# A change to a kernel

A Trainium2 kernel in Tile. Each change is traced through the code before it is run; then its result is given, and at the end why.

## The inputs

From the reference program:

~~~python
D_MODEL = 1024
BATCH = 1
SEQ = 1024
DEPTH = 1
PLE_DIM = 256
HEAD_DIM = 64
ATTN_WIDTH = D_MODEL // 2
ATTN_HEADS = ATTN_WIDTH // HEAD_DIM
SSM_WIDTH = D_MODEL - ATTN_WIDTH
SSM_GROUP = 16
SSM_GROUPS = SSM_WIDTH // SSM_GROUP
SSM_STATE = 64
MIX_WIDTH = ATTN_WIDTH + SSM_WIDTH
IN_WIDTH = 4 * ATTN_WIDTH + 2 * SSM_WIDTH
DILATED_CONFIGS = ((128, 1), (512, 4), (2048, 16))
BLOCK_Q = 128
EPS = 1e-6
DT_MIN = 1e-3
DT_MAX = 1e-1
kernel_name = "hymba_s5_longnet_hybrid"
_drawn_inputs = setup_inputs
def setup_inputs(seed: int = 0) -> dict:
    key = jax.random.key(seed)
    ks = jax.random.split(key, 24)
    f32 = jnp.float32
    nrm = lambda k, shape, scale: jax.random.normal(k, shape, f32) * scale
    x = nrm(ks[0], (BATCH, SEQ, D_MODEL), 1.0)
    p = nrm(ks[1], (DEPTH, BATCH, SEQ, PLE_DIM), 1.0)
    mix_norm = 1.0 + nrm(ks[2], (DEPTH, D_MODEL), 0.02)
    w_in = nrm(ks[3], (DEPTH, D_MODEL, IN_WIDTH), D_MODEL ** -0.5)
    q_norm = 1.0 + nrm(ks[4], (DEPTH, HEAD_DIM), 0.02)
    k_norm = 1.0 + nrm(ks[5], (DEPTH, HEAD_DIM), 0.02)
    n_idx = jnp.arange(SSM_STATE, dtype=f32)
    lambda_re = -0.5 + nrm(ks[6], (DEPTH, SSM_GROUPS, SSM_STATE), 0.01)
    lambda_im = math.pi * n_idx + nrm(ks[7], (DEPTH, SSM_GROUPS, SSM_STATE), 0.01)
    log_dt = jax.random.uniform(ks[8], (DEPTH, SSM_GROUPS), f32, math.log(DT_MIN), math.log(DT_MAX))
    b_re = nrm(ks[9], (DEPTH, SSM_GROUPS, SSM_STATE, SSM_GROUP), (2.0 * SSM_GROUP) ** -0.5)
    b_im = nrm(ks[10], (DEPTH, SSM_GROUPS, SSM_STATE, SSM_GROUP), (2.0 * SSM_GROUP) ** -0.5)
    c_re = nrm(ks[11], (DEPTH, SSM_GROUPS, SSM_GROUP, SSM_STATE), (2.0 * SSM_STATE) ** -0.5)
    c_im = nrm(ks[12], (DEPTH, SSM_GROUPS, SSM_GROUP, SSM_STATE), (2.0 * SSM_STATE) ** -0.5)
    d_skip = nrm(ks[13], (DEPTH, SSM_WIDTH), 1.0)
    w_glu = nrm(ks[14], (DEPTH, SSM_WIDTH, SSM_WIDTH), SSM_WIDTH ** -0.5)
    b_glu = nrm(ks[15], (DEPTH, SSM_WIDTH), 0.02)
    w_out = nrm(ks[16], (DEPTH, MIX_WIDTH, D_MODEL), MIX_WIDTH ** -0.5)
    ple_norm = 1.0 + nrm(ks[17], (DEPTH, D_MODEL), 0.02)
    w_ple_gate = nrm(ks[18], (DEPTH, D_MODEL, D_MODEL), D_MODEL ** -0.5)
    w_ple_proj = nrm(ks[19], (DEPTH, PLE_DIM, D_MODEL), PLE_DIM ** -0.5)
    return {"x": x, "p": p, "mix_norm": mix_norm, "w_in": w_in, "q_norm": q_norm,
            "k_norm": k_norm, "lambda_re": lambda_re, "lambda_im": lambda_im, "log_dt": log_dt,
            "b_re": b_re, "b_im": b_im, "c_re": c_re, "c_im": c_im, "d_skip": d_skip,
            "w_glu": w_glu, "b_glu": b_glu, "w_out": w_out, "ple_norm": ple_norm,
            "w_ple_gate": w_ple_gate, "w_ple_proj": w_ple_proj}
def setup_inputs(seed=0):
    import zlib
    import numpy as np
    out = dict(_drawn_inputs(seed))
    spreads = {}
    factors = {'mix_norm': 8.0,
     'q_norm': 8.0,
     'k_norm': 8.0,
     'lambda_re': 64.0,
     'lambda_im': 60.088,
     'log_dt': 60.4,
     'b_re': 64.0,
     'b_im': 64.0,
     'c_re': 64.0,
     'c_im': 64.0,
     'b_glu': 39.639,
     'ple_norm': 64.0,
     'p': 2.9,
     'w_ple_gate': 4.34,
     'w_ple_proj': 2.901}
    for name, (base, spread) in spreads.items():
        noise = np.random.default_rng([zlib.crc32(name.encode()), seed]).standard_normal(out[name].shape)
        drawn = base * np.exp(spread * noise) if base else spread * noise
        out[name] = __import__('jax').numpy.asarray(drawn.astype(out[name].dtype))
    for name, factor in factors.items():
        out[name] = (out[name] * factor).astype(out[name].dtype)
    return out
~~~

## The kernel

This version passes the check below. Parts that the changes do not touch are left out, as marked.

~~~python
import math
from contextlib import ExitStack
import numpy as np
import concourse.bass as bass
import concourse.tile as tile
from concourse import mybir
from concourse._compat import with_exitstack
F32 = mybir.dt.float32
F32R = mybir.dt.float32r
F16 = mybir.dt.float16
I32 = mybir.dt.int32
AF = mybir.ActivationFunctionType
OP = mybir.AluOpType
AX = mybir.AxisListType
BANKS = {"big": 2, "s": 3, "t": 2, "pv": 1}
PSUM = bass.MemoryType.PSUM
DRAM = bass.MemoryType.DRAM
AHEAD = 3000
WARM = 5
DT = 2
WQ = 1
XA = 1
MX = "S"
GL = "QV"
UE = "QV"
SB2 = "QQQQQQQV"
GA = 1
GB = ("big", "s", "big", "s")
LASTC = ((0, 512), (512, 768), (768, 1024))
YP = (1000, 1000)
SE = "VVVVVQVV"
XC = 512
RAW = (3, 2)
LE = "QQQQQQQQ"
HE = "VVVVVVVV"
EY = "QVQVQVQV"
LG = "QV"
LO = {"s": "QV", "a": "QV"}
LP = {"s": 3000, "a": 3000}
EM = "VVVV"
EG = "QQQQ"
EA = "QQ"
ATT = 100
GS = (1, 1, 1, 1, 1, 0, 0, 0)
VS = (1, 1, 1, 1, 1, 1, 1, 1)
VB = ("big", "big", "t", "big", "big", "big", "big", "big")
QB = ("big", "s", "big", "s")
VG = ((0, 1), (2,), (3,), (4,), (5,), (6,), (7,))
OS = (2,) * 8 + (3,) * 8
PB = {"prb": (2, 2), "hl": (2, 2), "pt": (3, 2)}
SB = (2, 1, 1, 1, 4, 4, 4, 6)
P = 128
S = 1024
D = 1024
KT = 8
NB = 8
H = 8
G = 32
EPS = 1e-6
MAGIC = 12582912.0
PIO2 = (1.5703125, 4.837512969970703125e-4, 7.54978995489188216e-8)
LN2 = (0.693359375, -2.12194440e-4)
EXPC = (1.9875691500e-4, 1.3981999507e-3, 8.3334519073e-3, 4.1665795894e-2, 1.6666665459e-1, 5.0000001201e-1)
SINC = (-1.9515295891e-4, 8.3321608736e-3, -1.6666654611e-1)
COSC = (2.443315711809948e-5, -1.388731625493765e-3, 4.166664568298827e-2)
@with_exitstack
def hybrid_layer(ctx: ExitStack, tc: tile.TileContext, a: dict, dbg=None):
    nc = tc.nc
    V, A, Q, T = nc.vector, nc.scalar, nc.gpsimd, nc.tensor
    E = {"Q": Q, "V": V}
    cp = ctx.enter_context(tc.tile_pool(name="cp", bufs=1))
    ps = ctx.enter_context(tc.tile_pool(name="ps", bufs=2, space=PSUM))
    dr = ctx.enter_context(tc.tile_pool(name="dr", bufs=1, space=DRAM))
    def bank(tag, name, shape=(P, 512)):
        return ps.tile(list(shape), F32, tag=tag, name=name, bufs=BANKS[tag])
    def const(name, shape, src):
        t = cp.tile(list(shape), F32, name=name)
        nc.sync.dma_start(t, src)
        return t
    def bcast_rows(ap, n):
        return ap.unsqueeze(0).to_broadcast([P, n])
    u_s = dr.tile([4, 8, P, P], F32, name="u_s")
    k_s = dr.tile([512, 240], F32, name="k_s")
    sg_s = dr.tile([512, S], F32, name="sg_s")
    sa_s = dr.tile([512, S], F32, name="sa_s")
    yg_s = dr.tile([512, S], F32, name="yg_s")
    h_s = dr.tile([D, S], F32, name="h_s")
    def mm3(o, lh, ll, rh, rl, first, last):
        T.matmul(o, lh, rh, start=first, stop=False)
        T.matmul(o, lh, rl, start=False, stop=False)
        T.matmul(o, ll, rh, start=False, stop=last)
    def rsqrt(pool, v, shape, tag, steps=3):
        y = pool.tile(list(shape), I32, tag=tag + "y", name=tag + "y")
        t = pool.tile(list(shape), F32, tag=tag + "t", name=tag + "t")
        V.tensor_scalar(y, v.bitcast(I32), 1, None, op0=OP.logical_shift_right)
        V.tensor_scalar(y, y, -1.0, float(0x5F3759DF), op0=OP.mult, op1=OP.add)
        f = y.bitcast(F32)
        for _ in range(steps):
            V.tensor_tensor(t, f, f, op=OP.mult)
            V.scalar_tensor_tensor(t, t, -0.5, v, op0=OP.mult, op1=OP.mult)
            V.scalar_tensor_tensor(f, t, 1.5, f, op0=OP.add, op1=OP.mult)
        return f
    ident = cp.tile([P, P], F32, name="ident")
    wp = ctx.enter_context(tc.tile_pool(name="wp", bufs=4, side="right"))
    rp = ctx.enter_context(tc.tile_pool(name="rp", bufs=2, side="right"))
    ph1 = ExitStack()
    rawp = [ph1.enter_context(tc.tile_pool(name="raw1", bufs=RAW[0], side="right"))]
    xp = ph1.enter_context(tc.tile_pool(name="xp", bufs=1, side="right"))
    mixn = xp.tile([P, KT], F32, name="mixn")
    MQ = {"Q": Q, "A": A, "S": nc.sync}
    ones = cp.tile([P, 1], F32, name="ones")
    warm = cp.tile([P, 1], F32, name="warm")
    with tc.high_priority(offset=2 * AHEAD):
        V.memset(ones, 1.0)
        A.activation(warm, ones, AF.Square)
        MQ[MX].dma_start(mixn, a["mix_norm"])
        wt_ = bank("t", "warm", (P, 256))
        for _ in range(WARM):
            T.matmul(wt_, ones.to_broadcast([P, P]), ones.to_broadcast([P, 256]), start=True, stop=True)
    sp = ExitStack()
    s1 = sp.enter_context(tc.tile_pool(name="s1", bufs=1))
    wbp = sp.enter_context(tc.tile_pool(name="wbp", bufs=2))
    def load_w(pool, src, k, c0, tagp="w", gain=None, nbuf=8, norm=None, lo="QV", pri=AHEAD):
        with tc.high_priority(offset=pri):
            return load_w_(pool, src, k, c0, tagp, gain, nbuf, norm, lo)
    def load_w_(pool, src, k, c0, tagp, gain, nbuf, norm, lo_on):
        raw = rawp[0].tile([P, 512], F32, tag="wr", name=f"{tagp}r{k}_{c0}")
        nc.sync.dma_start(raw, src[k * P:(k + 1) * P, c0:c0 + 512])
        th, tl = ("pg", "pg") if tagp == "pg" else (tagp + "h", tagp + "l")
        hi = pool.tile([P, 512], F32R, tag=th, name=f"{tagp}h{k}_{c0}", bufs=nbuf)
        lo = pool.tile([P, 512], F32R, tag=tl, name=f"{tagp}l{k}_{c0}", bufs=nbuf)
        if norm is not None:
            A.activation(ev(f"fro{k}"), raw, AF.Square, scale=mixn[:, k:k + 1], accum_out=norm)
        if gain is None:
            A.activation(hi, raw, AF.Copy)
            E[lo_on[k % len(lo_on)]].tensor_tensor(lo, raw, hi.bitcast(F32), op=OP.subtract)
        else:
            A.activation(hi, raw, AF.Copy, scale=gain)
            V.scalar_tensor_tensor(lo, raw, gain, hi.bitcast(F32), op0=OP.mult, op1=OP.subtract)
        return hi, lo
    xh = [xp.tile([P, S], F32R, name=f"xh{k}") for k in range(KT)]
    xl = [xp.tile([P, S], F32R, name=f"xl{k}") for k in range(KT)]
    rrp = ExitStack()
    rr = rrp.enter_context(tc.tile_pool(name="rr", bufs=1, side="right"))
    rrow = rr.tile([P, S], F32, name="rrow")
    xrp = ExitStack()
    xq = xrp.enter_context(tc.tile_pool(name="xq", bufs=1, side="right"))
    ss = xq.tile([P, S], F32, name="ss")
    col = cp.tile([P, 3 * NB], F32, name="col")
    rcol, rsq_, vcol = col[:, 0:NB], col[:, NB:2 * NB], col[:, 2 * NB:3 * NB]
    def stats(ss, name, out_col, out_row):
        t = bank("t", name + "c", (P, NB))
        for b in range(NB):
            T.matmul(t[:, b:b + 1], ss[:, b * P:(b + 1) * P], ones, start=True, stop=True)
        V.tensor_scalar(vcol, t, 1.0 / D, EPS, op0=OP.mult, op1=OP.add)
        r = rsqrt(cp, vcol, [P, NB], "rs")
        V.tensor_copy(out_col, r)
        for n in range(2):
# ... lines 159 to 165 left out
    for k in range(KT):
        xr = xq.tile([P, S], F32, tag="xr", name=f"xr{k}", bufs=4)
        with tc.high_priority(offset=AHEAD):
            nc.sync.dma_start(xr[:, 0:XC], a["x"][k * P:(k + 1) * P, 0:XC])
        wu.append(load_w(wp, a["w_in"], k, 2048))
        if XC < S:
            with tc.high_priority(offset=AHEAD):
                nc.sync.dma_start(xr[:, XC:], a["x"][k * P:(k + 1) * P, XC:])
        if k == 0:
            nc.sync.dma_start(ident, a["ident"])
        for n in range(2):
            c = slice(n * 512, (n + 1) * 512)
            with tc.high_priority(offset=AHEAD if k < XA else 0):
                A.activation(xh[k][:, c], xr[:, c], AF.Copy, scale=mixn[:, k:k + 1])
                V.scalar_tensor_tensor(xl[k][:, c], xr[:, c], mixn[:, k:k + 1], xh[k].bitcast(F32)[:, c],
                                       op0=OP.mult, op1=OP.subtract)
        for j in range(6):
# ... lines 183 to 186 left out
        if k == 0:
            A.activation(ss, xr, AF.Square)
        else:
            A.activation(xr, xr, AF.Square)
            (Q if k % 2 else V).tensor_tensor(ss, ss, xr, op=OP.add)
    uraw = [xq.tile([P, S], F32, tag="xr", name=f"uraw{f}", bufs=4) for f in range(4)]
    with tc.high_priority(offset=AHEAD):
        for j in range(6):
            A.activation(uraw[j // 2][:, (j % 2) * 512:(j % 2 + 1) * 512], acc[j], AF.Copy)
    acc = [bank("big", f"u{j}") for j in (6, 7)]
    for k in range(KT):
        for n in range(2):
            mm3(acc[n], wu[k][0][:, 3 * P:], wu[k][1][:, 3 * P:], xh[k][:, n * 512:(n + 1) * 512],
                xl[k][:, n * 512:(n + 1) * 512], k == 0, k == KT - 1)
    with tc.high_priority(offset=AHEAD):
        for n in range(2):
            A.activation(uraw[3][:, n * 512:(n + 1) * 512], acc[n], AF.Copy)
    with tc.high_priority(offset=AHEAD):
        stats(ss, "st1", rcol, rrow)
        V.tensor_tensor(rsq_, rcol, rcol, op=OP.mult)
    def p16(name):
        return s1.tile([P, G, 16], F32, tag="p16", name=name, bufs=7)
    def par(name, shape, src):
        t = p16(name) if len(shape) == 3 else s1.tile(list(shape), F32, name=name)
        for hf in range(2):
            nc.sync.dma_start(t[hf * 64:(hf + 1) * 64], src)
        return t
    lre = par("lre", [P, G], a["lambda_re"])
    lim = par("lim", [P, G], a["lambda_im"])
    ldt = s1.tile([P, G], F32, name="ldt")
# ... lines 217 to 221 left out
    dsk = s1.tile([P, 4], F32, name="dsk")
    nc.sync.dma_start(dsk, a["d_skip"])
    eye16 = s1.tile([P, 16], F32, name="eye16")
    nc.sync.dma_start(eye16, a["eye16"])
    sgn = s1.tile([P, 1], F32, name="sgn")
# ... lines 227 to 229 left out
    def tmp(shape=(P, G), dt=F32, tag=None, bufs=12):
        cnt[0] += 1
        return s1.tile(list(shape), dt, tag=tag or "tmp", name=f"tmp{cnt[0]}", bufs=bufs)
    def named(n, shape=(P, G)):
        return s1.tile(list(shape), F32, name=n)
    def tt(o, x, y, op):
        V.tensor_tensor(o, x, y, op=op)
        return o
    def ts(o, x, s, op, s2_=None, op2=None):
        if op2 is None:
            V.tensor_scalar(o, x, s, None, op0=op)
        else:
            V.tensor_scalar(o, x, s, s2_, op0=op, op1=op2)
        return o
    def stt(o, x, s, y, op, op2):
        V.scalar_tensor_tensor(o, x, s, y, op0=op, op1=op2)
        return o
    def exp_exact(o, x):
# ... lines 248 to 250 left out
        ts(kf, kf, MAGIC, OP.subtract)
        r = stt(tmp(), kf, -LN2[0], xc, OP.mult, OP.add)
        stt(r, kf, -LN2[1], r, OP.mult, OP.add)
        q = ts(tmp(), r, EXPC[0], OP.mult)
        for c in EXPC[1:]:
            stt(q, q, c, r, OP.add, OP.mult)
        stt(q, q, 1.0, r, OP.add, OP.mult)
        ts(q, q, 1.0, OP.add)
        ki = tmp((P, G), I32, tag="tmpi", bufs=2)
# ... lines 260 to 268 left out
    ts(kf, kf, MAGIC, OP.subtract)
    r = stt(tmp(), kf, -PIO2[0], th, OP.mult, OP.add)
    stt(r, kf, -PIO2[1], r, OP.mult, OP.add)
    stt(r, kf, -PIO2[2], r, OP.mult, OP.add)
    z = tt(tmp(), r, r, OP.mult)
    sn = ts(tmp(), z, SINC[0], OP.mult, SINC[1], OP.add)
    tt(sn, sn, z, OP.mult)
    stt(sn, sn, SINC[2], z, OP.add, OP.mult)
    stt(sn, sn, 1.0, r, OP.add, OP.mult)
    cs = ts(tmp(), z, COSC[0], OP.mult, COSC[1], OP.add)
    tt(cs, cs, z, OP.mult)
    stt(cs, cs, COSC[2], z, OP.add, OP.mult)
    stt(cs, cs, -0.5, z, OP.add, OP.mult)
    ts(cs, cs, 1.0, OP.add)
    fl = ts(tmp(), kf, 0.25, OP.mult, -0.375, OP.add)
    ts(fl, fl, MAGIC, OP.add)
    ts(fl, fl, MAGIC, OP.subtract)
    qd = stt(tmp(), fl, -4.0, kf, OP.mult, OP.add)
    hh = ts(tmp(), qd, 2.0, OP.is_ge)
    od = stt(qd, hh, -2.0, qd, OP.mult, OP.add)
    ev = ts(tmp(), od, -1.0, OP.mult, 1.0, OP.add)
    ts(hh, hh, -2.0, OP.mult, 1.0, OP.add)
# ... lines 291 to 320 left out
    def bc(x, n):
        return x.unsqueeze(2).to_broadcast([P, G, n])
# ... lines 323 to 330 left out
    pa, pb = named("pa", (P, G, 9)), named("pb", (P, G, 9))
    for hf, (x0, y0) in enumerate(((1.0, 0.0), (0.0, -1.0))):
        hs = slice(hf * 64, hf * 64 + 64)
        V.memset(pa[hs, :, 0], x0)
# ... lines 335 to 398 left out
    def feat_tile(w, f, n, tag, name):
        o = bank(tag, name)
        c = slice(n * 512, (n + 1) * 512)
        for k in range(KT):
            mm3(o, w[k][0][:, f * P:(f + 1) * P], w[k][1][:, f * P:(f + 1) * P],
                xh[k][:, c], xl[k][:, c], k == 0, k == KT - 1)
        return o
    def ev(name, shape=(P, 512)):
        return rp.tile(list(shape), F32, tag="ev", name=name, bufs=4)
    def wa(name, shape, dt=F32):
        return rp.tile(list(shape), dt, tag="wa", name=name, bufs=2)
    def wb(name, shape, dt=F32):
        return wbp.tile(list(shape), dt, tag="wb", name=name, bufs=2)
    for f in range(4):
        ust = [ev(f"ust{f}{e}", (P, 4, P)) for e in range(2)]
        for n in range(2):
# ... lines 415 to 417 left out
            for e in range(2):
              with tc.high_priority(offset=AHEAD):
                E[UE[e]].tensor_tensor(ust[e][:, :, n * 64:(n + 1) * 64].rearrange("p c (b h) -> p c b h", b=4),
                                ov[:, e], rv[:, e], op=OP.mult)
# ... lines 422 to 424 left out
    s2 = sp.enter_context(tc.tile_pool(name="s2", bufs=2))
    kz = s1.tile([P, 240], F32, name="kz")
    bm = [s1.tile([P, 4, 64], F32, name=f"bm{j}") for j in range(2)]
# ... lines 428 to 430 left out
    def q4(name, shape=(P, 4, P), tag="tt", bufs=SB[7]):
        return s2.tile(list(shape), F32, tag=tag, name=name, bufs=bufs)
    def over_l(x, n):
        return x.unsqueeze(3).to_broadcast([P, 4, n, 16])
    def over_c(x, n):
        return x.unsqueeze(2).to_broadcast([P, 4, n, 16])
    def ssm_kernels(f):
        wt = s2.tile([P, 8, P], F32, tag="wt", name=f"wt{f}", bufs=SB[1])
# ... lines 439 to 441 left out
        for h2 in range(2):
# ... lines 443 to 465 left out
            gts.append(gt)
        stt(kz[:, 112:128], eye16, dsk[:, f:f + 1], kp[:, 0:16], OP.mult, OP.add)
        A.activation(kz[:, 128:240], kp[:, 16:P], AF.Copy)
        nc.sync.dma_start(k_s[fr], kz)
# ... lines 470 to 473 left out
    def ssm_inputs(f):
        ut = s2.tile([P, 8, P], F32, tag="ut", name=f"ut{f}", bufs=SB[0])
        nc.sync.dma_start(ut.rearrange("p g k -> p (g k)"), u_s[f].rearrange("j (c g) k -> (j c) (g k)", g=8))
        return ut
# ... lines 478 to 483 left out
        def hi_(x):
            return x[:, gs].unsqueeze(3).to_broadcast([P, 4, 8, 16])
        def lo_(x):
            return x[:, gs].unsqueeze(2).to_broadcast([P, 4, 8, 16])
        def v4(x):
            return x.rearrange("p g (a b) -> p g a b", b=16)
        w = q4("ew" + nm)
        Q.tensor_tensor(v4(ec), hi_(eac), lo_(ebc), op=OP.mult)
        E[SE[4]].tensor_tensor(v4(w), hi_(eas), lo_(ebs), op=OP.mult)
        E[SE[5]].tensor_tensor(ec, ec, w, op=OP.subtract)
        w = q4("ex" + nm)
        Q.tensor_tensor(v4(es), hi_(eas), lo_(ebc), op=OP.mult)
        E[SE[6]].tensor_tensor(v4(w), hi_(eac), lo_(ebs), op=OP.mult)
        E[SE[7]].tensor_tensor(es, es, w, op=OP.add)
# ... lines 498 to 522 left out
    def ssm_out(f, h2, xpv, ygt, cps, ut, wt):
        cpw, nm = cps[h2], f"_{f}{h2}"
        uth, wth = ut[:, 4 * h2:4 * h2 + 4], wt[:, 4 * h2:4 * h2 + 4]
        yp = bank("s", "yp" + nm)
        for j in range(4):
            o = yp[:, j * P:(j + 1) * P]
            T.matmul(o, uth[:, j, :], wth[:, j, :], start=True, stop=False)
            T.matmul(o, xpv[:, j, :], cpw[:, j, 1:9, :].rearrange("p l c -> p (l c)"), start=False, stop=True)
        for e in range(2):
            A.activation(ygt[e][:, :, 4 * h2:4 * h2 + 4, :].rearrange("p i g c -> p g i c"),
                         yp.rearrange("p (g i c) -> p g i c", g=4, i=8)[:, :, 4 * e:4 * e + 4], AF.Gelu)
    def ssm_store(f, ygt):
        fr = slice(f * P, (f + 1) * P)
        for e in range(2):
            yt = bank("t", f"yt{f}{e}")
            for c in range(4):
                T.transpose(yt[:, c * P:(c + 1) * P],
                            ygt[1 - e][:, 3 - c].rearrange("p g c -> p (g c)"), ident)
            yo = wb(f"yo{f}{e}", (P, 8, 4, 16))
            A.activation(yo.rearrange("p b c h -> p c b h"),
                         yt.rearrange("p (c b h) -> p c b h", c=4, b=8), AF.Copy)
            nc.sync.dma_start(
                yg_s[fr].rearrange("p (b c e h) -> p b c e h", b=8, c=4, e=2)[:, :, :, e, :], yo)
    ker, inp, xpv, ygt = {0: ssm_kernels(0)}, {0: ssm_inputs(0)}, {}, {}
    for i in range(9):
        f, h2 = divmod(i, 2)
        if i < 8:
            xpv[i] = ssm_scan(f, h2, *ker[f][:2], inp[f])
            if not h2 and f < 3:
                ker[f + 1], inp[f + 1] = ssm_kernels(f + 1), ssm_inputs(f + 1)
        if i:
            f, h2 = divmod(i - 1, 2)
            if not h2:
                ygt[f] = [wa(f"ygt{f}{e}", (P, 4, 8, 16)) for e in range(2)]
            ssm_out(f, h2, xpv[i - 1], ygt[f], ker[f][1], inp[f], ker[f][2])
            if h2:
                ssm_store(f, ygt[f])
    sp.close()
    for c0, dst in ((2560, sg_s), (1536, sa_s)):
        w = [load_w(wp, a["w_in"], k, c0, lo=GL) for k in range(KT)]
        for f in range(4):
            for n in range(2):
                o = feat_tile(w, f, n, "big", f"g{c0}{f}{n}")
                gt_ = ev(f"gate{c0}{f}{n}")
                with tc.high_priority(offset=AHEAD):
                    V.tensor_tensor(gt_, o, rrow[:, n * 512:(n + 1) * 512], op=OP.mult)
                    A.activation(gt_, gt_, AF.Silu)
# ... lines 570 to 572 left out
    def tok_tiles(w, bs, names, tag):
        os_ = [bank(tag, name) for name in names]
        for k in range(KT):
            for o, b in zip(os_, bs):
                c = slice(b * P, (b + 1) * P)
                mm3(o, xh[k][:, c], xl[k][:, c], w[k][0], w[k][1], k == 0, k == KT - 1)
        return os_
    at = kvp.enter_context(tc.tile_pool(name="at", bufs=1))
    ph2 = ExitStack()
    b2 = ph2.enter_context(tc.tile_pool(name="b2", bufs=2))
    b3, turn = [], {}
    def b2t(tag, name, shape, bufs, dt=F32):
        return b2.tile(list(shape), dt, tag=tag, name=name, bufs=bufs)
    def buf(tag, name, shape, dt=F32):
        turn[tag] = turn.get(tag, 0) + 1
        i = b3 and turn[tag] % sum(PB[tag]) >= PB[tag][0]
        return b3[0].tile(list(shape), dt, tag=tag, name=name, bufs=PB[tag][1]) if i else \
            b2t(tag, name, shape, PB[tag][0], dt)
    def halves(name):
        return buf("hl", name, (P, 10, P), F16)
    qh, ql, ks = (at.tile([P, H, S], F16, name=n) for n in ("qh", "ql", "ks"))
    gv = b2t("prb", "gv", (P, 64), PB["prb"][0])
    vc = at.tile([P, 4, H, 2, 64], F16, name="vc")
    gq, gk = ev("gq", (P, 64)), ev("gk", (P, 64))
    nc.sync.dma_start(gq, bcast_rows(a["q_norm"], 64))
    nc.sync.dma_start(gk, bcast_rows(a["k_norm"], 64))
    gc = cp.tile([P, 4], F32, name="gc")
    gm, lm, igm = gc[:, 0:1], gc[:, 1:2], gc[:, 2:3]
    stt(gv, gq, -0.125, gk, OP.mult, OP.mult)
    V.tensor_reduce(gm, gv, axis=AX.X, op=OP.max)
    V.tensor_reduce(lm, gv, axis=AX.X, op=OP.min)
    stt(gm, lm, -1.0, gm, OP.mult, OP.max)
    ts(gm, gm, 1.0, OP.max)
    V.reciprocal(igm, gm)
    ts(gv, gv, igm, OP.mult)
    mask = const("mask", [P, 4 * P + 7 * 32], a["mask"])
    ts(mask, mask, igm, OP.mult, -1.0, OP.mult)
    def per_head(x):
        return x.unsqueeze(2).to_broadcast([P, 8, 64])
    for which, c0 in (("q", 0), ("k", 512)):
        w = [load_w(wp, a["w_in"], k, c0) for k in range(KT)]
        for bp in range(4):
            ms = rp.tile([P, 2, 8], F32, tag="ms", name=f"ms{which}{bp}")
            raws = []
            pair = (2 * bp, 2 * bp + 1)
            for b, o in zip(pair, tok_tiles(w, pair, [f"{which}{b}" for b in pair], QB[bp])):
                o = o.rearrange("p (h d) -> p h d", d=64)
                raw, sq = ev(f"raw{which}{b}", (P, 8, 64)), wa(f"sq{which}{b}", (P, 8, 64))
                with tc.high_priority(offset=100):
                    A.activation(sq, o, AF.Square)
                    if which == "q":
                        V.tensor_tensor(raw, o, gv.unsqueeze(1).to_broadcast([P, 8, 64]), op=OP.mult)
                    else:
                        A.activation(raw, o, AF.Copy)
                V.tensor_reduce(ms[:, b % 2], sq, axis=AX.X, op=OP.add)
                raws.append(raw)
            bs = slice(2 * bp, 2 * bp + 2)
            tt(ms, ms, rsq_[:, bs].unsqueeze(2).to_broadcast([P, 2, 8]), OP.mult)
            ts(ms, ms, 1.0 / 64, OP.mult, EPS, OP.add)
            rs = rsqrt(rp, ms, [P, 2, 8], "qs")
            tt(rs, rs, rcol[:, bs].unsqueeze(2).to_broadcast([P, 2, 8]), OP.mult)
            for b in (2 * bp, 2 * bp + 1):
                raw, c = raws[b % 2], slice(b * P, (b + 1) * P)
                Q.tensor_tensor(raw, raw, per_head(rs[:, b % 2]), op=OP.mult)
                if which == "q":
                    both = raw.unsqueeze(2).to_broadcast([P, 8, 2, 64])
                    hi, lo = (halves(f"{which}{n}{b}")[:, 0:8] for n in "hl")
                    hv, lv = (t_.rearrange("p h (u d) -> p h u d", u=2) for t_ in (hi, lo))
                    A.activation(hv, both, AF.Copy)
                    tt(lv, both, hv, OP.subtract)
                    nc.sync.dma_start(qh[:, :, c], hi, transpose=True)
                    nc.sync.dma_start(ql[:, :, c], lo, transpose=True)
                else:
                    hl = halves(f"{which}{b}")[:, 0:8]
                    A.activation(hl[:, :, 0:64], raw, AF.Copy)
                    tt(hl[:, :, 64:128], raw, hl[:, :, 0:64], OP.subtract)
                    nc.sync.dma_start(ks[:, :, c], hl, transpose=True)
    ma, ms_ = {}, {}
    def split(hi, lo, src, eng=Q):
        A.activation(hi, src, AF.Copy)
        eng.tensor_tensor(lo, src, hi.bitcast(F32), op=OP.subtract)
    def mdense(b, n):
        return mask[:, (3 - b) * P:(3 - b + n) * P]
    def mfar(b):
        return mask[:, 4 * P + (7 - b) * 32:4 * P + (7 - b) * 32 + P]
    dense_kb = {0: (0, 1), 1: (0, 2), 2: (0, 3), 3: (0, 4), 4: (3, 5), 5: (4, 6), 6: (4, 7), 7: (4, 8)}
    def far_scores(far, b, hd):
        for qq, st_ in ((qh, True), (ql, False)):
            for c in range(4):
                T.matmul(far[32 * c:32 * c + 32], qq[:, hd, b * P + 32 * c:b * P + 32 * c + 32],
                         ks[:, hd, 0:512].rearrange("p (b q) -> p b q", q=P)[:, :, 32 * c:32 * c + 32],
                         start=st_, stop=not st_, tile_position=(0, 32 * c))
    def attention():
        held = []
        def output(b):
            n, at_ = b // 4, atok.pop(b)
            gl = b3[0].tile([P, 4, P], F32, tag="ga", name=f"ga{b}", bufs=GA)
            nc.sync.dma_start(gl, sa_s.rearrange("(r p) t -> p r t", p=P)[:, :, b * P:(b + 1) * P])
            tp = bank("t", f"at{b}").rearrange("p (r t) -> p r t", t=P)
            for j in range(4):
                T.transpose(tp[:, j], at_[:, j], ident)
            tt(gl, tp, gl, OP.mult)
            if b % 4 == 0:
                ma[n] = quad(f"mah{n}"), quad(f"mal{n}")
            split(*(t_[:, b % 4] for t_ in ma[n]), gl.rearrange("p r t -> p (r t)"), E[EA[b % 2]])
        atok = {}
        for b in range(NB):
            k0, k1 = dense_kb[b]
            n, nf = k1 - k0, int(b >= 4)
            nt, m = n + nf, {0: 4, 1: 2}.get(b, 1)
            st = b2t("st", f"st{b}", (P, 24), 2)
            mx, mf, dn = (st[:, 8 * j:8 * j + 8] for j in range(3))
            pv = bank("pv", f"pv{b}").rearrange("p (h d) -> p h d", d=64)
            first = True
            def row_min(hd, out, sc, msk, init, acc_):
                V.tensor_tensor_reduce(out, sc, msk, gm, init, op0=OP.add, op1=OP.min, accum_out=acc_[:, hd:hd + 1])
            for h0 in range(0, H, m):
                pr_ = buf("prb", f"p{b}{h0}", (P, 5, P))
                sc = bank("s", f"sc{b}{h0}")
                if b == 7 and h0 % 4 == 0:
                    far7 = bank("t", f"far{b}{h0}")
                    for j in range(4):
                        far_scores(far7[:, j * P:(j + 1) * P], b, h0 + j)
                elif nf and b < 7:
                    far_scores(sc[:, n * P:nt * P], b, h0)
                for i in range(m):
                    for qq, st_ in ((qh, True), (ql, False)):
                        T.matmul(sc[:, i * n * P:(i + 1) * n * P], qq[:, h0 + i, b * P:(b + 1) * P],
                                 ks[:, h0 + i, k0 * P:k1 * P], start=st_, stop=not st_)
                if nf:
                    far = far7[:, h0 % 4 * P:(h0 % 4 + 1) * P] if b == 7 else sc[:, n * P:nt * P]
                    row_min(h0, pr_[:, 0], far, mfar(b), 3.3e38, mf)
                for i in range(m):
                    hc = slice(h0 + i, h0 + i + 1)
                    pb_ = pr_[:, i * nt:(i + 1) * nt]
                    row_min(h0 + i, pb_[:, nf:nt].rearrange("p a b -> p (a b)"), sc[:, i * n * P:(i + 1) * n * P],
                            mdense(n - 1, n), mf[:, hc] if nf else 3.3e38, mx)
                    A.activation(pb_, pb_, AF.Exp, bias=mx[:, hc], scale=-1.0, accum_out=dn[:, hc])
                na = m * nt
                hl = halves(f"hl{b}{h0}")
                V.tensor_copy(hl[:, 0:na], pr_[:, 0:na])
                E[LE[b]].tensor_tensor(hl[:, na:2 * na], pr_[:, 0:na], hl[:, 0:na], op=OP.subtract)
                pt = buf("pt", f"pt{b}{h0}", (P, 10, P), F16)
                nc.sync.dma_start(pt[:, 0:2 * na], hl[:, 0:2 * na], transpose=True)
                for i in range(m):
                    hd = h0 + i
                    end = hd == H - 1
                    for j in range(n):
                        for lp, lv in ((0, 0), (0, 1), (1, 0)):
                            T.matmul(pv[:, hd], pt[:, nf + i * nt + j + na * lp, :], vv[:, k0 + j, hd, lv, :],
                                     start=first, stop=end and not nf and j == n - 1 and lp == 1)
                            first = False
                    if nf:
                        for lp, lv in ((0, 0), (0, 1), (1, 0)):
                            for c in range(4):
                                T.matmul(pv[32 * c:32 * c + 32, hd], pt[:, na * lp, 32 * c:32 * c + 32],
                                         vc[:, c, hd, lv, :], start=False, stop=end and lp == 1,
                                         tile_position=(0, 32 * c))
                if h0 + m < H:
                    yield
            if b >= 2:
                for b_ in list(atok):
                    output(b_)
            V.reciprocal(dn, dn)
            ts(dn, dn, isv, OP.mult)
            atok[b] = wa(f"atok{b}", (P, 4, P))
            tt(atok[b].rearrange("p r (h d) -> p (r h) d", d=64), pv, dn.unsqueeze(2).to_broadcast([P, 8, 64]), OP.mult)
            if b >= 2:
                output(b)
            yield
    att = attention()
    def step(n):
        for _ in range(n):
            with tc.high_priority(offset=ATT):
                next(att, None)
    vv = at.tile([P, NB, H, 2, 64], F16, name="vv")
    sc_ = cp.tile([P, 12 + NB], F32, name="vscale")
    fro, sv, isv, rv = sc_[:, 0:8], sc_[:, 8:9], sc_[:, 9:10], sc_[:, 12:12 + NB]
    w = [load_w(wp, a["w_in"], k, 1024, norm=fro[:, k:k + 1]) for k in range(KT)]
    with tc.high_priority(offset=AHEAD):
        V.tensor_reduce(sc_[:, 10:11], fro, axis=AX.X, op=OP.add)
        fp = bank("t", "fp", (P, 1))
        T.matmul(fp, ones.to_broadcast([P, P]), sc_[:, 10:11], start=True, stop=True)
        V.tensor_copy(sc_[:, 11:12], fp)
        sr = rsqrt(cp, sc_[:, 11:12], [P, 1], "rs", 0)
        ts(sv, sr, 1024.0, OP.mult)
        V.reciprocal(isv, sv)
        ts(rv, rcol, sv, OP.mult)
    for g in VG:
      for b, o in zip(g, tok_tiles(w, g, [f"v{b}" for b in g], VB[g[0]])):
        if b == 4:
            for kb in range(4):
                for c in range(4):
                    nc.sync.dma_start(vc[32 * kb:32 * kb + 32, c], vv[32 * c:32 * c + 32, kb])
        with tc.high_priority(offset=AHEAD):
            o3 = o.rearrange("p (h d) -> p h d", d=64)
            A.activation(vv[:, b, :, 0, :], o3, AF.Copy, scale=rv[:, b:b + 1])
            stt(vv[:, b, :, 1, :], o3, rv[:, b:b + 1], vv[:, b, :, 0, :], OP.mult, OP.subtract)
        step(VS[g[-1]])
    ph1.close()
    rawp[0] = ctx.enter_context(tc.tile_pool(name="raw2", bufs=RAW[1], side="right"))
    mpx = ExitStack()
    mp = mpx.enter_context(tc.tile_pool(name="mp", bufs=6, side="right"))
    b3.append(ph2.enter_context(tc.tile_pool(name="b3", bufs=2, side="right")))
    def quad(name):
        return mp.tile([P, 4, 512], F32R, tag="mx", name=name, bufs=6)
    def ld(name):
        return ev(name)
    bg = cp.tile([P, 4], F32, name="bg")
    nc.sync.dma_start(bg, a["b_glu"])
    ts(bg, bg, 0.5, OP.mult)
    w = [load_w(wp, a["w_glu"], k, 0, lo=LG) for k in range(4)]
    yg = []
    for n in range(2):
        yg.append((quad(f"ygh{n}"), quad(f"ygl{n}")))
        for k in range(4):
            y = ld(f"yl{k}{n}")
            with tc.high_priority(offset=YP[n]):
                nc.sync.dma_start(y, yg_s[k * P:(k + 1) * P, n * 512:(n + 1) * 512])
                split(yg[n][0][:, k], yg[n][1][:, k], y, E[EY[4 * n + k]])
    for n in range(2):
        c = slice(n * 512, (n + 1) * 512)
        ms_[n] = quad(f"msh{n}"), quad(f"msl{n}")
        for f in range(4):
            o = bank("big", f"glu{f}{n}")
            for k in range(4):
                mm3(o, w[k][0][:, f * P:(f + 1) * P], w[k][1][:, f * P:(f + 1) * P], yg[n][0][:, k], yg[n][1][:, k],
                    k == 0, k == 3)
            y = ld(f"ym{f}{n}")
            nc.sync.dma_start(y, yg_s[f * P:(f + 1) * P, c])
            gl = ld(f"gm{f}{n}")
            nc.sync.dma_start(gl, sg_s[f * P:(f + 1) * P, c])
            E[EG[f]].tensor_tensor(y, y, gl, op=OP.mult)
            A.activation(gl, o, AF.Tanh, bias=bg[:, f:f + 1], scale=0.5)
            stt(y, gl, 1.0, y, OP.add, OP.mult)
            split(ms_[n][0][:, f], ms_[n][1][:, f], y, E[EM[f]])
            step(GS[4 * n + f])
    def out_proj(part, src, scale, done):
        w = {}
        for sec in range(2):
            for k in range(4):
                w[k, sec] = load_w(wp, a["w_out"], k + 4 * (part == "s"), sec * 512, lo=LO[part], pri=LP[part])
        for n in range(2):
            c = slice(n * 512, (n + 1) * 512)
            for f in range(KT):
                sec, fs = f // 4, slice(f % 4 * P, (f % 4 + 1) * P)
                xr = ev(f"xo{part}{f}{n}")
                nc.sync.dma_start(xr, src[f * P:(f + 1) * P, c])
                o = bank("big", f"o{part}{f}{n}")
                for k in range(4):
                    if part == "s":
                        oo, xs = o, (t_[:, k] for t_ in ms_[n])
                    else:
                        oo = o.rearrange("p (b t) -> p b t", t=P)
                        xs = (t_.rearrange("p b (r t) -> p b r t", t=P)[:, :, k] for t_ in ma[n])
                    mm3(oo, w[k, sec][0][:, fs], w[k, sec][1][:, fs], *xs, k == 0, k == 3)
                stt(xr, o, scale, xr, OP.mult, OP.add)
                done(f, n, c, xr)
                if part == "s":
                    step(OS[n * 8 + f])
    def spill(f, n, c, xr):
        nc.sync.dma_start(h_s[f * P:(f + 1) * P, c], xr)
    out_proj("s", a["x"], 0.5, spill)
    step(64)
    ph2.close()
    kvp.close()
    hp = ctx.enter_context(tc.tile_pool(name="hp", bufs=1))
    ssb = hp.tile([P, S], F32, name="ssb")
    plen = hp.tile([P, KT], F32, name="plen")
    nc.sync.dma_start(plen, a["ple_norm"])
    hh_ = [hp.tile([P, S], F32R, name=f"hh{k}") for k in range(KT)]
    hl_ = [hp.tile([P, S], F32R, name=f"hl{k}") for k in range(KT)]
    def finish(f, n, c, xr):
        A.activation(hh_[f][:, c], xr, AF.Copy)
        tt(hl_[f][:, c], xr, hh_[f].bitcast(F32)[:, c], OP.subtract)
        if f == 0:
            A.activation(ssb[:, c], xr, AF.Square)
        else:
            A.activation(xr, xr, AF.Square)
            E[SB2[f]].tensor_tensor(ssb[:, c], ssb[:, c], xr, op=OP.add)
    out_proj("a", h_s, 1.0, finish)
    rrow = hp.tile([P, S], F32, name="rrow2")
    mpx.close()
    ep = ctx.enter_context(tc.tile_pool(name="ep", bufs=24, side="right"))
    def page(name, dt=F32R):
        return ep.tile([P, 512], dt, tag="pg", name=name, bufs=24)
    stats(ssb, "st2", rcol, rrow)
    pp = {}
    for k in range(2):
        for n in range(2):
            pp[k, n] = page(f"ph{k}{n}"), page(f"pl{k}{n}")
            pr_ = ld(f"pr{k}{n}")
            nc.sync.dma_start(pr_, a["p"][k * P:(k + 1) * P, n * 512:(n + 1) * 512])
            split(*pp[k, n], pr_)
    for sec in range(2):
        w = [load_w(wp, a["w_ple_gate"], k, sec * 512, gain=plen[:, k:k + 1]) for k in range(KT)]
        wq = [load_w(ep, a["w_ple_proj"], k, sec * 512, "pg", nbuf=24) for k in range(2)]
        for fi in range(4):
            f = sec * 4 + fi
            fs = slice(fi * P, (fi + 1) * P)
            last = f == 7
            def proj():
                for n in range(2):
                    es.append(bank("t", f"pe{f}{n}"))
                    for k in range(2):
                        mm3(es[n], wq[k][0][:, fs], wq[k][1][:, fs], *pp[k, n], k == 0, k == 1)
            def gate(os_, cs):
                for k in range(KT):
                    for o, c in zip(os_, cs):
                        mm3(o[:, 0:c.stop - c.start], w[k][0][:, fs], w[k][1][:, fs], hh_[k][:, c], hl_[k][:, c],
                            k == 0, k == KT - 1)
            def store(o, c):
                n, d, m = c.start // 512, slice(c.start % 512, (c.stop - 1) % 512 + 1), c.stop - c.start
                hs, gt_ = (page(f"{x}{f}{c.start}", F32)[:, 0:m] for x in ("hs", "gg"))
                Q.tensor_tensor(hs, hh_[f].bitcast(F32)[:, c], hl_[f].bitcast(F32)[:, c], op=OP.add)
                tt(gt_, o[:, 0:m], rrow[:, c], OP.mult)
                A.activation(gt_, gt_, AF.Sigmoid)
                tt(gt_, es[n][:, d], gt_, OP.mult)
                (V if last else Q).tensor_tensor(gt_, gt_, hs, op=OP.add)
                nc.sync.dma_start(a["out"][f * P:(f + 1) * P, c], gt_)
            es = []
            if last:
                proj()
                for c in LASTC:
                    o = bank("big" if c[0] % 1024 == 0 else "s", f"gt{f}{c[0]}")
                    gate([o], [slice(*c)])
                    store(o, slice(*c))
            else:
                cs = [slice(0, 512), slice(512, S)]
                os_ = [bank(GB[fi], f"gt{f}{n}") for n in range(2)]
                gate(os_, cs)
                proj()
                for o, c in zip(os_, cs):
                    store(o, c)
def _tokens(x):
    f = x.shape[1]
    y = np.asarray(x).reshape(8, 16, 2, 4, f)[:, :, ::-1, ::-1, :]
    return np.ascontiguousarray(y.transpose(4, 0, 3, 2, 1).reshape(f, S))
def _untokens(y):
    f = y.shape[0]
    x = np.asarray(y).reshape(f, 8, 4, 2, 16).transpose(1, 4, 3, 2, 0)[:, :, ::-1, ::-1, :]
    return np.ascontiguousarray(x.reshape(S, f))
def _w_in_columns():
    n = np.arange(3072)
    n[2048:2560] = n[2048:2560].reshape(4, 8, 16).transpose(0, 2, 1).reshape(512)
    return n
def _mask():
# ... lines 920 to 923 left out
    def lnn(dl):
        n = ((dl >= 0) & (dl <= 128)).astype(int) + ((dl >= 0) & (dl % 4 == 0) & (dl <= 512)) \
            + ((dl >= 0) & (dl % 16 == 0) & (dl <= 2048))
        return np.where(n > 0, np.log(np.maximum(n, 1)), neg).astype(np.float32)
    m = np.zeros((P, 4 * P + 7 * 32), np.float32)
    for i, d in enumerate((3, 2, 1, 0)):
        m[:, i * P:(i + 1) * P] = lnn(off[:, None] + 128 * d - off[None, :])
    s = np.arange(32)
    e2, h2 = 1 - s // 16, s % 16
    for i, d in enumerate((7, 6, 5, 4, 3, 2, 1)):
        k = (8 * h2 + 4 * e2)[None, :] + c[:, None]
        m[:, 4 * P + i * 32:4 * P + (i + 1) * 32] = neg if d == 1 else lnn(off[:, None] + 128 * d - k)
    return m
def _layout(inputs):
    i = {k: np.asarray(v) for k, v in inputs.items()}
    c = np.ascontiguousarray
    def cols(v):
        return c(v.reshape(-1, P).T)
    return {
# ... lines 943 to 963 left out
        "eye16": c(np.tile(np.eye(16, dtype=np.float32), (8, 1))),
        "mask": _mask(),
    }
def kernel(**inputs):
# ... lines 968 to 971 left out
    for name, v in _layout(inputs).items():
        arrays[f"in_{name}"] = v
        aps[name] = nc.dram_tensor(f"in_{name}", v.shape, mybir.dt.from_np(v.dtype), kind="ExternalInput").ap()
    aps["out"] = nc.dram_tensor("out_t", (D, S), F32, kind="ExternalOutput").ap()
    with tile.TileContext(nc, schedule_with_timeline_sim=True) as tc:
        hybrid_layer(tc, aps)
    r = run_bass_kernel_spmd(nc, [arrays], core_ids=[0])
    return _untokens(r.results[0]["out_t"])[None]
~~~

## The check

Each version is built for the chip and then run in the instruction-level simulator with its race detector on. The run must end, and the outputs must be finite and agree with the reference within bounds. A version can fail by a data race, a semaphore race, a deadlock, NaN or inf, wrong values, a read of memory that it has not written, or a refusal by the build. The simulator fills memory that was never written with NaN and refuses most reads of bytes that still belong to an earlier tile. Tile gives a tile its slot at its first write; tiles of one tag take their slots in the order in which the code first writes them, while other ready work may be reordered; a deadlock over slots is found when the kernel is built.

## Change 1, to the kernel above

~~~diff
--- before.py
+++ after.py
@@ -27,6 +27,9 @@
 GA = 1
 GB = ("big", "s", "big", "s")
 LASTC = ((0, 512), (512, 768), (768, 1024))
+FP = 1000
+BO = (1, 2, 3, 7, 6, 5, 4, 0)
+NA = (1, 0)
 YP = (1000, 1000)
 SE = "VVVVVQVV"
 XC = 512
@@ -40,13 +43,13 @@
 EM = "VVVV"
 EG = "QQQQ"
 EA = "QQ"
-ATT = 100
-GS = (1, 1, 1, 1, 1, 0, 0, 0)
-VS = (1, 1, 1, 1, 1, 1, 1, 1)
+ATT = 300
+GS = (2, 2, 2, 2, 0, 0, 0, 0)
+VS = (0, 1, 1, 1, 2, 2, 2, 2)
 VB = ("big", "big", "t", "big", "big", "big", "big", "big")
 QB = ("big", "s", "big", "s")
 VG = ((0, 1), (2,), (3,), (4,), (5,), (6,), (7,))
-OS = (2,) * 8 + (3,) * 8
+OS = (2, 1, 1, 1, 1, 1, 1, 1) + (4,) * 8
 PB = {"prb": (2, 2), "hl": (2, 2), "pt": (3, 2)}
 SB = (2, 1, 1, 1, 4, 4, 4, 6)
 P = 128
@@ -672,11 +675,11 @@
             for j in range(4):
                 T.transpose(tp[:, j], at_[:, j], ident)
             tt(gl, tp, gl, OP.mult)
-            if b % 4 == 0:
+            if n not in ma:
                 ma[n] = quad(f"mah{n}"), quad(f"mal{n}")
             split(*(t_[:, b % 4] for t_ in ma[n]), gl.rearrange("p r t -> p (r t)"), E[EA[b % 2]])
         atok = {}
-        for b in range(NB):
+        for i_, b in enumerate(BO):
             k0, k1 = dense_kb[b]
             n, nf = k1 - k0, int(b >= 4)
             nt, m = n + nf, {0: 4, 1: 2}.get(b, 1)
@@ -730,14 +733,14 @@
                                          tile_position=(0, 32 * c))
                 if h0 + m < H:
                     yield
-            if b >= 2:
+            if i_ >= 2:
                 for b_ in list(atok):
                     output(b_)
             V.reciprocal(dn, dn)
             ts(dn, dn, isv, OP.mult)
             atok[b] = wa(f"atok{b}", (P, 4, P))
             tt(atok[b].rearrange("p r (h d) -> p (r h) d", d=64), pv, dn.unsqueeze(2).to_broadcast([P, 8, 64]), OP.mult)
-            if b >= 2:
+            if i_ >= 2:
                 output(b)
             yield
     att = attention()
@@ -799,25 +802,27 @@
                 mm3(o, w[k][0][:, f * P:(f + 1) * P], w[k][1][:, f * P:(f + 1) * P], yg[n][0][:, k], yg[n][1][:, k],
                     k == 0, k == 3)
             y = ld(f"ym{f}{n}")
-            nc.sync.dma_start(y, yg_s[f * P:(f + 1) * P, c])
             gl = ld(f"gm{f}{n}")
-            nc.sync.dma_start(gl, sg_s[f * P:(f + 1) * P, c])
-            E[EG[f]].tensor_tensor(y, y, gl, op=OP.mult)
-            A.activation(gl, o, AF.Tanh, bias=bg[:, f:f + 1], scale=0.5)
-            stt(y, gl, 1.0, y, OP.add, OP.mult)
-            split(ms_[n][0][:, f], ms_[n][1][:, f], y, E[EM[f]])
+            with tc.high_priority(offset=FP):
+                nc.sync.dma_start(y, yg_s[f * P:(f + 1) * P, c])
+                nc.sync.dma_start(gl, sg_s[f * P:(f + 1) * P, c])
+                E[EG[f]].tensor_tensor(y, y, gl, op=OP.mult)
+                A.activation(gl, o, AF.Tanh, bias=bg[:, f:f + 1], scale=0.5)
+                stt(y, gl, 1.0, y, OP.add, OP.mult)
+                split(ms_[n][0][:, f], ms_[n][1][:, f], y, E[EM[f]])
             step(GS[4 * n + f])
     def out_proj(part, src, scale, done):
         w = {}
         for sec in range(2):
             for k in range(4):
                 w[k, sec] = load_w(wp, a["w_out"], k + 4 * (part == "s"), sec * 512, lo=LO[part], pri=LP[part])
-        for n in range(2):
+        for i, n in enumerate((0, 1) if part == "s" else NA):
             c = slice(n * 512, (n + 1) * 512)
             for f in range(KT):
                 sec, fs = f // 4, slice(f % 4 * P, (f % 4 + 1) * P)
                 xr = ev(f"xo{part}{f}{n}")
-                nc.sync.dma_start(xr, src[f * P:(f + 1) * P, c])
+                with tc.high_priority(offset=FP):
+                  nc.sync.dma_start(xr, src[f * P:(f + 1) * P, c])
                 o = bank("big", f"o{part}{f}{n}")
                 for k in range(4):
                     if part == "s":
@@ -826,10 +831,11 @@
                         oo = o.rearrange("p (b t) -> p b t", t=P)
                         xs = (t_.rearrange("p b (r t) -> p b r t", t=P)[:, :, k] for t_ in ma[n])
                     mm3(oo, w[k, sec][0][:, fs], w[k, sec][1][:, fs], *xs, k == 0, k == 3)
-                stt(xr, o, scale, xr, OP.mult, OP.add)
-                done(f, n, c, xr)
+                with tc.high_priority(offset=FP):
+                    stt(xr, o, scale, xr, OP.mult, OP.add)
+                    done(f, n, c, xr)
                 if part == "s":
-                    step(OS[n * 8 + f])
+                    step(OS[i * 8 + f])
     def spill(f, n, c, xr):
         nc.sync.dma_start(h_s[f * P:(f + 1) * P, c], xr)
     out_proj("s", a["x"], 0.5, spill)
~~~

### Trace

1. Hunks in order.
- `FP`, `BO`, `NA`: one priority, a block order for `attention`, a half order for `out_proj("a")`.
- `ATT` 300; `GS`, `VS`, `OS`: how many generator steps are traced at each call site.
- `if n not in ma`: when the `mx` tiles `mah`/`mal` are made.
- `enumerate(BO)`, `i_ >= 2`: block order and deferral of `output`; tags `wa`, `ga`, `st`, banks `pv`, `s`, `t`, reads of `vv`, `vc`.
- GLU epilogue: `ld(gm)` moved ahead of the first DMA, body under priority `FP`; tag `ev`.
- `out_proj`: order `NA`, priorities, `OS[i * 8 + f]`.

2. Steps per block. `m` is 4 for b=0, 2 for b=1, else 1, so the blocks take 2, 4 and 8 steps. With `BO`:
- b1: steps 1–4
- b2: 5–12
- b3: 13–20
- b7: 21–28
- b6: 29–36
- b5: 37–44
- b4: 45–52
- b0: 53–54

The total is 54, as before (2+4+48). `output` first runs at `i_ == 2`, the end of b3, step 20: `output(1)`, `output(2)`, then `output(3)`. Later outputs come at 28, 36, 44, 52, 54.

3. V loop. `step(VS[g[-1]])` runs for g[-1] = 1..7: 1, 1, 1, 2, 2, 2, 2, cumulative 1, 2, 3, 5, 7, 9, 11. Is any `vv` block read before it is written?
- Step 1 follows group (0,1). b1 has `dense_kb` (0,2) and reads `vv[:, 0]`, `vv[:, 1]`, both written.
- Step 5 opens b2, range (0,3), after v4; `vv[:, 2]` was written two groups earlier.
- b3 (step 13) and b7 (step 21, `vv[:, 4:8]` and `vc`) come after the loop ends. `vc` is filled at `b == 4`.

Every read has an earlier writer.

4. Names bound late. `quad` and `b3[0]` exist only after `ph1.close()`; `output` needs both. The V loop stops at step 11, before step 20. `buf` tests `b3 and ...`, so an empty `b3` falls to `b2t`. `isv` is read at step 4, after `V.reciprocal(isv, sv)`. No name is missing.

5. GLU loop. `GS` gives cumulative 13, 15, 17, 19 in n=0, then 19 through n=1. No `output` falls here. `OS[0]` = 2 gives steps 20 and 21 after tile (n=0, f=0) of `out_proj("s")`. Seven single steps reach 28 at f=7. The n=1 half adds 4 per tile: 32, 36, 40, 44, 48, 52, 56 (past 54). `step(64)` then finds the generator finished; `next(att, None)` tolerates that.

6. Tag `mx`, 6 slots. Can a first write wait on a release that depends on it? First writes in code order:
- ygh0, ygl0, ygh1, ygl1, msh0, msl0 fill the six slots.
- msh1, msl1 need yg0 released; its last readers are the `glu{f}0` matmuls, which depend on nothing later.
- mah0, mal0 (step 20) need yg1 released; the `glu{f}1` matmuls are traced earlier and do not depend on attention.
- mah1, mal1 come at step 28, `output(7)`, since `7 // 4 = 1` is not yet in `ma`. Live tiles are ms0, ms1, ma0, so ms0 must be released. Its last reader is `mm3` for `os70` (f=7, n=0), traced just before `step(OS[7])`, which is exactly step 28.

The counts line up to the step. One more step earlier in `GS` or `OS` would have placed the write ahead of that matmul. As written, `mm3` of `os70` precedes it.

7. Tag `wa`, 2 slots. atok1 (step 4) and atok2 (step 12) hold both. Earlier `sq` and `ygt` tiles have their readers traced before. At step 20 the `for b_ in list(atok)` loop traces both outputs before `atok[3] = wa(...)` is written. From then on each `atok` is consumed at once. Before, blocks 0 and 1 were held; now it is 1 and 2, still two tiles. Bank `pv` (1 slot) for b3 needs the `tt(atok[2], pv, ...)` read, which has its slot.

8. Does `output(1)` stall the GLU? It waits for `mx` slots, freed by the n=1 GLU matmuls. Those need `big` banks, `ev` tiles and msh1's slot. None of these is held by attention after the q/k loop: besides `mx`, whose slots go in order of first write, attention uses `s`, `t`, `pv`, `prb`, `hl`, `pt`, `st`, `ga`, `wa`. Each `output` holds one `t` bank while its `tt(gl, tp, gl)` waits on `ga` (1 slot). Of the PSUM banks `out_proj("s")` uses only `big`, and attention holds no `ev` tile, so the wait for ms0 at step 28 has no path back.

9. Bank `t`, 2 slots, with b7 moved forward. `far7` is taken at h0 = 0 and 4 (steps 21, 25) and read by `row_min` over the next four steps. `at7` is taken at step 28, after far70's last read at step 24. `VB[2] = "t"` for v2 is released after its own two reads. At most two are wanted together.

10. Contents of `ma`. `split` writes column `b % 4` of `ma[b // 4]`: ma0 receives 1, 2, 3 and finally 0 (step 54); ma1 receives 3, 2, 1, 0 from blocks 7, 6, 5, 4. All eight columns are written before `out_proj("a")`. In `output`, `n` is local and does not touch the loop's `n`. The old test `b % 4 == 0` would have failed at b=1; `n not in ma` creates each pair once.

11. Per-block state. `first = True`, `st`, `pv`, `m`, `nf`, `mfar(b)` and `dense_kb[b]` are all keyed by `b` and set anew per block, so no value carries over from the previous block. The `pv` group is unchanged: `start=first` on the first matmul only, disjoint columns per head, the first idiom that the Trainium skill, "PSUM — Partial Sum Buffer", gives for groups sharing a bank. `_mask` is partly left out; its indexing is untouched.

12. Tag `ev`, 4 slots. In the GLU body, `y` is still first written before `gl`. `gl` is read by `tensor_tensor(y, y, gl)` and then overwritten by Tanh; Tile tracks that write after read whatever the priority. In `out_proj`, each `xr` is released after `stt` and `done`, which depend on nothing traced later. `gq` and `gk` are long released.

13. `NA = (1, 0)`. `c` follows `n`, `ma[n]` follows `n`, `h_s` columns follow `c`. In `finish`, `f == 0` writes `ssb[:, c]` first for each half, so either order initialises it. For part "s", `i == n`, so `OS` indexes as before. `h_s` is a pool tile, spilled in full before the reads are traced. Pool closes are unchanged, and those of `ph2` and `kvp` follow `step(64)`.

14. Space. No tile shape or `bufs` changes; both `b2` and `b3` still see every tag of `PB`. No new instruction or operand appears.

15. Weighing. No read lacks a writer, no count exceeds its slots, and values do not depend on block order. The riskiest new access is the first write of mah1 at step 28, which needs ms0's slots. It is closed by `step(OS[i * 8 + f])` standing after the f=7 `mm3`, with cumulative count 19+2+7 = 28. The remaining risk is a slot deadlock caused by the new priorities in the scheduler, which no dependency traced above produces. The version is expected to pass.

Verdict before the run: it passes the check (chance of passing: 82 in 100).

### Result

The version read memory that it had not written, or went out of bounds.

~~~text
RuntimeError: Attempt to read data for sbuf tensor vv_3100 (id: 566) accessed memory that's potentially conflicting with
  - ut2_1313 (line 478, id: 293)
~~~

## Trying a fix

The message says that a read of `vv` (`vv_3100`, id 566) met bytes still owned by `ut2` (`ut2_1313`, id 293), so `vv` had not written them. `step(VS[g[-1]])` is indented inside the `for b, o` loop, so it runs once per block. For group (0, 1), block 0 therefore calls `step(VS[1])`, one step, before `vv[:, 1]` is written. The new `BO` starts with block 1, whose `dense_kb` is (0, 2), so that step reads `vv[:, 0]` and `vv[:, 1]`; the old first block read only `vv[:, 0]`. The double call also makes 12 steps of the traced 11. The count must follow the block just written: `step(VS[b])` uses `VS[0] = 0`, keeps `BO` and restores 11. The `GS` and `OS` calls run once per tile.

~~~diff
--- before.py
+++ after.py
@@ -772,5 +772,5 @@
             A.activation(vv[:, b, :, 0, :], o3, AF.Copy, scale=rv[:, b:b + 1])
             stt(vv[:, b, :, 1, :], o3, rv[:, b:b + 1], vv[:, b, :, 0, :], OP.mult, OP.subtract)
-        step(VS[g[-1]])
+        step(VS[b])
     ph1.close()
     rawp[0] = ctx.enter_context(tc.tile_pool(name="raw2", bufs=RAW[1], side="right"))
~~~

Block 0 now takes no step, and the first attention step follows both writes of `vv[:, 1]`. The V loop reaches 1, 2, 3, 5, 7, 9, 11; the GLU loop ends at 19. Step 20 then follows the first tile of `out_proj("s")`, and step 28 its f=7 matmuls, so `mah1` comes after the readers of `ms0`. No tile or slot is added. The remaining risk is a slot deadlock or wrong value from the new priorities and order, which the first fault could have hidden. Chance of passing: 85 in 100.

The patched version passed the check.

The run confirms that one step count per block lets this version pass; the patched version was not run on a chip. The patch cures the fault: it changes when attention steps are traced and silences nothing. It gives up only the early step after block 0, so each later V-loop total is one lower, and keeps the rest of the change. No run tested the priorities, `NA` or the `ma` test alone.

## Why change 1 failed

The rule that decides the case is the check's own: most reads of bytes that still belong to an earlier tile are refused, and this read was one of them. In straight code Tile by itself makes a read wait only for a write traced before it, never for one traced later.

In the passing kernel the same line stood at the same indentation. Block order protected it: block 0 has range (0, 1) for both its steps, and block 1 began after v2.

A chip would be harmed too: heads 0 and 1 of query block 1 would multiply old fp32 bytes read as F16 values (not run).

The trace in hindsight. Step 3 went wrong: "`step(VS[g[-1]])` runs for g[-1] = 1..7" and "Step 1 follows group (0,1)". It assumed one call per group. Its close, "Every read has an earlier writer", and step 15's "No read lacks a writer" are false for the same reason. The calls number eight, with cumulative counts 1, 2, 3, 4, 6, 8, 10, 12. The new `VS[0]` = 0 is never indexed by `g[-1]`.

The trace's counts are those of the patched version, so in the failing version later steps come earlier than traced. Step 4: the V loop ends at 12, not 11. Step 5: the GLU gives 14, 16, 18, 20, so `output` does fall there, and step 28 comes at f=6. Steps 6 and 8: mah0 and mal0 are written before msh1 and take yg0's slots. Steps 6 and 15: mah1's write is traced before the `mm3` of `os70`, and the run reported no slot deadlock, so the place named riskiest was not the reported fault.

To carry over. When a change reorders the blocks of a generator that is advanced by `step` calls inside a producer loop, or alters the step counts, read from the indentation which loop each call belongs to and which table entry it indexes. Then check each step's reads, from the first step on, against the writes traced so far.
